# A change to a kernel

A Trainium2 kernel in Tile. Each change is traced through the code before it is run; then its result is given, and at the end why.

## The inputs

From the reference program:

~~~python
D_MODEL = 2048
BATCH = 1
SEQ = 512
DEPTH = 2
N_A_LAYERS = DEPTH // 2
N_B_LAYERS = DEPTH - N_A_LAYERS
SSM_WIDTH = D_MODEL // 2
SSM_GROUP = 16
SSM_GROUPS = SSM_WIDTH // SSM_GROUP
SSM_STATE = 64
DT_MIN = 0.001
DT_MAX = 0.1
N_HEADS = 16
HEAD_DIM = 128
N_KV_HEADS = 4
HEADS_PER_KV = N_HEADS // N_KV_HEADS
ATTN_WIDTH = N_HEADS * HEAD_DIM
KV_WIDTH = N_KV_HEADS * HEAD_DIM
N_BRANCH = 3
CMP_BLOCK = 32
CMP_STRIDE = 16
SEL_BLOCK = 64
N_SELECT = 16
WINDOW = 512
Q_BLOCK = 64
B_IN_WIDTH = ATTN_WIDTH * (1 + N_BRANCH) + N_BRANCH * N_HEADS
LN_EPS = 1e-5
DEEPNORM_ALPHA = (2 * DEPTH) ** 0.25
DEEPNORM_BETA = (8 * DEPTH) ** -0.25
MASK_VALUE = -1e30
FORCE_SCORE = 1e6
kernel_name = "yoco_s5_nsa_deepnorm_trunk"
~~~

The reference program's inputs, by name, type and shape:

~~~text
x: float32 [1, 512, 2048]
a_w_in: float32 [1, 2048, 2048]
a_lam_re: float32 [1, 64, 64]
a_lam_im: float32 [1, 64, 64]
a_log_dt: float32 [1, 64]
a_b_re: float32 [1, 64, 64, 16]
a_b_im: float32 [1, 64, 64, 16]
a_c_re: float32 [1, 64, 16, 64]
a_c_im: float32 [1, 64, 16, 64]
a_d: float32 [1, 1024]
a_w_glu: float32 [1, 1024, 1024]
a_b_glu: float32 [1, 1024]
a_w_out: float32 [1, 1024, 2048]
kv_w: float32 [2048, 3072]
cmp_pos_k: float32 [32, 128]
cmp_w1_k: float32 [4096, 128]
cmp_w2_k: float32 [128, 128]
cmp_pos_v: float32 [32, 128]
cmp_w1_v: float32 [4096, 128]
cmp_w2_v: float32 [128, 128]
b_w_in: float32 [1, 2048, 8240]
b_w_out: float32 [1, 2048, 2048]
ln_g: float32 [2, 2048]
ln_b: float32 [2, 2048]
~~~

## The kernel

This version passes the check below. Parts that the changes do not touch are left out, as marked.

~~~python
import math
from collections import deque
from contextlib import ExitStack
import numpy as np
import concourse.bass as bass
import concourse.tile as tile
from concourse import mybir
from concourse.masks import make_identity
F32 = mybir.dt.float32
F32R = mybir.dt.float32r
I32 = mybir.dt.int32
AF = mybir.ActivationFunctionType
OP = mybir.AluOpType
AX = mybir.AxisListType
PSUM = bass.MemoryType.PSUM
DRAM = bass.MemoryType.DRAM
T = 512
D = 2048
KD = D // 128
E = 1024
KE = E // 128
G = 64
GP = 8
L = 8
NCH = T // L
NH = 16
NKV = 4
ALPHA = 4.0 ** 0.25
LN_EPS = 1e-5
NEG = -1e30
MAGIC = 12582912.0
class Weights:
    RAW, HL = 3, 3
    def __init__(self, nc, pool, units):
        self.nc, self.pool, self.units = nc, pool, units
        self.extra, self.side, self.whole = {}, {}, set()
        self.pool_units = set()
        self.raw, self.hl = {}, {}
        self.nd = self.ns = 0
    def _dma(self):
        i = self.nd
        ap = self.units[i]
        t = self.pool.tile([128, 1024], F32, tag="wr", name="wr", bufs=self.RAW)
        n = ap.shape[1]
        self.nc.sync.dma_start(t[:, :n], ap)
        self.raw[i] = t
        self.nd += 1
    def _split(self):
# ... lines 49 to 51 left out
        if i in self.side:
            pool, k = self.side[i]
            t = pool.tile([128, k, 2 * (n // k)], F32R, name="wside")
# ... lines 55 to 62 left out
        hl = pool.tile([128, 2, 1024], F32R, tag="hl" + tag, name="hl", bufs=bufs)
        h, l = hl[:, 0], hl[:, 1]
        self.nc.scalar.copy(h[:, :n], r[:, :n])
        eng = self.nc.gpsimd if i in self.pool_units else self.nc.vector
        eng.tensor_tensor(l[:, :n], r[:, :n], h[:, :n].bitcast(F32), OP.subtract)
        self.hl[i] = hl if i in self.whole else (h, l)
        self.ns += 1
    def ahead(self, i, loads=RAW - 1):
        i = min(i, len(self.units) - 1)
        while self.ns <= i:
            while self.nd <= min(self.ns + loads, len(self.units) - 1):
                self._dma()
            self._split()
        while self.nd <= min(self.ns + loads, len(self.units) - 1):
            self._dma()
    def get(self, i, ahead=2, loads=RAW - 1):
        self.ahead(i + ahead, loads)
        return self.hl.pop(i)
class Background:
    def __init__(self, lanes, in_turn=False):
        self.order = (lambda i: i) if in_turn else (lambda i: self.ready[i])
        self.lanes = [deque() for _ in range(lanes)]
        self.ready = [0] * lanes
        self.now = 0
    def add(self, lane, gen):
        self.lanes[lane].append(gen)
    def advance(self, lane):
        q, ended = self.lanes[lane], False
        while q:
            try:
                gap = next(q[0])
            except StopIteration:
                q.popleft()
                ended = True
                continue
            if gap is False:
                return ended
            self.ready[lane] = self.now + (GAP if gap is None else gap)
            return True
        return ended
    def step(self):
        for lane in sorted(range(len(self.lanes)), key=self.order):
            if self.advance(lane):
                return True
        return False
    def tick(self, n=3, most=1):
        self.now += n
        for lane in sorted(range(len(self.lanes)), key=self.order):
            if self.ready[lane] <= self.now and self.advance(lane):
                most -= 1
                if not most:
                    return
    def drain(self):
        while self.step():
            pass
        assert not any(self.lanes)
GAP = 18
REST = 21
GS = (12, 24, 24, 24, 24, 21, 24)
GC = (18, 18, 18)
GV = (24, 24, 24, 24, 24, 24)
LANES = (0, 2, 3, 1)
TICK = (3, 1)
def emit(tc, A, out):
    nc = tc.nc
    V, S, P, PE, SP = nc.vector, nc.scalar, nc.gpsimd, nc.tensor, nc.sync
    units, index = [], {}
    def add_units(name, ap, lo=0):
        for i in range(ap.shape[0]):
            index[name, i] = len(units)
            units.append(ap[i])
    units += [A["w_in_a"][0][:, :512], A["w_in_a"][0][:, 512:]] + [A["w_in_a"][i] for i in range(1, 8)]
    for what in L0_TILES:
        index[what] = len(units)
        n = what[1] - 4 if what[0] == "u" else 4 + what[1]
        units += [A["w_in_b"][2 * n], A["w_in_b"][2 * n + 1]]
    add_units("w_glu", A["w_glu"])
    index["w_out"] = len(units)
    units += [A["w_out"][4 * cc + i] for cc, _ in OUT0 for i in range(4)]
    seq = layer1_sequence()
    for what in seq:
        index[what] = len(units)
        if what[0] == "gate":
            units.append(A["w_gate"][0])
        elif what[0] == "cmp":
            units.append(A["cmp_w1"][what[1], what[2]])
        else:
            ap = A["kv_w"] if what[0] == "kv" else A["b_w_in"]
            n = what[1] * NKV + what[2] if what[0] == "kv" else what[1] if what[0] == "q" \
                else NH + what[1] * NH + what[2]
            units += [ap[2 * n], ap[2 * n + 1]]
    index["b_w_out"] = len(units)
    units += [A["b_w_out"][8 * cc + i] for cc, _ in OUT1 for i in range(8)]
    with ExitStack() as top:
        const = top.enter_context(tc.tile_pool(name="const", reuse_waits="tile", bufs=1))
        wp = top.enter_context(tc.tile_pool(name="wp", reuse_waits="tile", bufs=1))
        xp = top.enter_context(tc.tile_pool(name="xp", reuse_waits="tile", bufs=1))
        dram = top.enter_context(tc.tile_pool(name="dram", bufs=1, space=DRAM))
        W = Weights(nc, wp, units)
        c = Core(tc, A, W, index, const, xp)
        c.scope, c.dram = top, dram
        sz_d = dram.tile([KE, 128, T], F32, name="sz_d")
        x1_d = dram.tile([4, 128, D], F32, name="x1_d")
        y_d = dram.tile([NH, 128, T], F32, name="y_d")
        with ExitStack() as sc:
            yh, yl, yscope = layer0_in(c, sc, sz_d)
        with yscope, ExitStack() as sc:
            xh, xl = project_out(c, sc, index["w_out"], OUT0, KE, yh, yl, lambda k: None, A["x"], A["ln_g"][0],
                                 A["ln_b"][0], x1_d, True)
        with ExitStack() as sc:
            y = layer1_in(c, sc, seq, xh, xl, y_d)
        with ExitStack() as sc:
            y.pool = sc.enter_context(tc.tile_pool(name="yr", reuse_waits="tile", bufs=5, side="right"))
            project_out(c, sc, index["b_w_out"], OUT1, NH, y.h, y.l, y.prep, x1_d, A["ln_g"][1], A["ln_b"][1], out, False)
class Core:
    def __init__(self, tc, A, W, index, const, xp):
        self.tc, self.nc, self.A, self.W, self.index, self.xp = tc, tc.nc, A, W, index, xp
        self.ident = const.tile([128, 128], F32, name="ident")
        make_identity(self.nc, self.ident)
    def mm3(self, o, sh, sl, mh, ml, start, stop):
        PE = self.nc.tensor
        PE.matmul(o, sh, mh, start=start, stop=False)
        PE.matmul(o, sh, ml, start=False, stop=False)
        PE.matmul(o, sl, mh, start=False, stop=stop)
    def split(self, src, h, l):
        self.nc.scalar.copy(h, src)
        self.nc.vector.tensor_tensor(l, src, h.bitcast(F32), OP.subtract)
def horner(V, out, x, c):
    V.tensor_scalar(out, x, c[-1], None, OP.mult)
    for k in range(len(c) - 2, -1, -1):
        V.scalar_tensor_tensor(out, out, c[k], x, OP.add, OP.mult)
def exp_f32(V, x, n, r, p, ni, out):
# ... lines 195 to 244 left out
def paced(gen, gap):
    for _ in gen:
        yield gap
PAD = 16 * (L - 1)
class S5:
    def __init__(self, c, sc, gT, bg):
        tc = c.tc
        self.bg, self.U = bg, {}
        self.u_d = c.dram.tile([8, GP, 16, L, NCH], F32, name="u_d")
        self.y_d = c.dram.tile([8, L, 16, GP, NCH], F32, name="ys_d")
        self.c, self.tc, self.nc, self.A, self.ident, self.gT = c, tc, tc.nc, c.A, c.ident, gT
        self.p1 = sc.enter_context(tc.tile_pool(name="s5p", reuse_waits="tile", bufs=1, side="right"))
        self.tb = sc.enter_context(tc.tile_pool(name="s5t", reuse_waits="tile", bufs=1, side="right"))
        self.ps = sc.enter_context(tc.tile_pool(name="s5ps", reuse_waits="tile", bufs=1, space=PSUM, side="right"))
        self.tab, self.raw, self.rot = {}, {}, {}
        self.summed = self.done = -1
        self.AC = None
        self.banks = False
        self.tri = self.p1.tile([128, L], F32, name="tri")
        self.nc.gpsimd.dma_start(self.tri, self.A["tri"])
        self.k_d = c.dram.tile([8, GP, PAD + 16 * 128], F32, name="k_d")
        zero = self.tb.tile([64, PAD], F32, tag="ta", name="zero")
        self.nc.vector.memset(zero, 0.0)
        self.nc.gpsimd.dma_start(self.k_d[:, :, :PAD].rearrange("t g n -> (t g) n"), zero)
    def load(self, ct):
        if ct >= 8 or ct in self.raw:
            return
        raw = self.tb.tile([128, 4, GP, 16], F32, tag="raw", name="raw", bufs=2)
        self.nc.gpsimd.dma_start(raw, self.A["bc"][ct])
        dk = self.tb.tile([16, GP, 16], F32, tag="dk", name="dk", bufs=2)
        self.nc.gpsimd.dma_start(dk, self.A["d"][ct].partition_broadcast(16))
        self.raw[ct] = raw, dk
    def params(self):
        nc, A, p1 = self.nc, self.A, self.p1
        V, S, P, SP = nc.vector, nc.scalar, nc.gpsimd, nc.sync
        scratch = self.tb.tile([128, 18, G], F32, tag="ta", name="scratch")
        pw = self.tb.tile([128, 17 * G], F32, tag="tb", name="pw")
        slot = iter(range(18))
        def new(nm):
            return scratch[:, next(slot)]
# ... lines 285 to 289 left out
        sg = p1.tile([128, 1], F32, name="sg")
# ... lines 291 to 307 left out
        X = pw[:, 512:].rearrange("p (g n) -> p g n", n=9)
        Y = p1.tile([128, G, 9], F32, name="Y")
        Xs = p1.tile([128, G, 9], F32, name="Xs")
# ... lines 311 to 323 left out
        cr = p1.tile([128, G], F32, name="cr")
        sci = p1.tile([128, G], F32, name="sci")
# ... lines 326 to 356 left out
        m8 = p1.tile([128, G], F32, name="m8")
# ... lines 358 to 362 left out
    def turns(self, cs, sn, c, u0, u1, u2, u3, d, e):
        P, p1 = self.nc.gpsimd, self.p1
        AC = p1.tile([128, 6, G], F32, name="AC")
        AS = p1.tile([128, 6, G], F32, name="AS")
        c0, s0 = cs, sn
        for j in range(1, 9):
            dc, ds_ = (AC[:, j - 3], AS[:, j - 3]) if j >= 3 else ((u0, u1) if j == 1 else (u2, u3))
            P.tensor_tensor(c, c0, s0, OP.subtract)
            P.tensor_tensor(d, c0, s0, OP.add)
# ... lines 372 to 388 left out
    def rotation(self, ct):
        P, tb = self.nc.gpsimd, self.tb
        gs = slice(ct * GP, ct * GP + GP)
        C, Sn = (tb.tile([128, GP, NCH], F32, tag=n, name=n, bufs=2) for n in ("C", "Sn"))
        t1 = tb.tile([128, GP, 32], F32, tag="rt1", name="rt1")
        t2 = tb.tile([128, GP, 32], F32, tag="rt2", name="rt2")
# ... lines 395 to 413 left out
    def tables(self, ct):
        nc, tb = self.nc, self.tb
        V, S, P, PE, SP = nc.vector, nc.scalar, nc.gpsimd, nc.tensor, nc.sync
        gs = slice(ct * GP, ct * GP + GP)
        t = {}
        def new(nm, shape, bufs=1, tag=None):
            t[nm] = tb.tile([128] + shape, F32, tag=tag or nm, name=nm, bufs=bufs)
            return t[nm]
# ... lines 422 to 439 left out
        kd = tb.tile([16, GP, 16], F32, tag="kd", name="kd")
# ... lines 441 to 458 left out
        kp = tb.tile([16, GP, L, 16], F32, tag="kp", name="kp")
        kps = self.ps.tile([16, GP * 128], F32, tag="y", name="kps")
        for g in range(GP):
            PE.matmul(kps[:, g * 128:g * 128 + 128], B1[:, g], W1[:, g, 0:8], start=True, stop=True)
        S.copy(kp, kps.rearrange("p (g j c) -> p g j c", g=GP, j=L))
        yield
# ... lines 465 to 475 left out
        for half in range(2):
            qps = self.ps.tile([128, 4, 128], F32, tag="tp", name="qps", bufs=2)
# ... lines 478 to 482 left out
    def bring(self, ct):
        SP = self.nc.sync
        yield 12
        while self.summed < ct - 2:
            yield False
        U = self.tb.tile([128, GP, NCH], F32, tag="U", name="U", bufs=2)
        SP.dma_start(U, self.u_d[ct].rearrange("g c s k -> (c s) g k"))
        self.U[ct] = U
        yield 2
    def land(self, ct):
        yield 12
        self.nc.sync.dma_start(self.gT[:, ct].rearrange("p (s k) -> p s k", s=L),
                                self.y_d[ct].rearrange("s c g k -> (c g) s k"))
        yield 12
        self.done = ct
        yield 2
    def apply(self, ct):
        nc, tb = self.nc, self.tb
        V, S, P, PE, SP = nc.vector, nc.scalar, nc.gpsimd, nc.tensor, nc.sync
        U, t = self.U.pop(ct), self.tab.pop(ct)
        C, Sn = self.rot.pop(ct)
        def swap(z, by):
            zs = tb.tile([128, GP, NCH], F32, tag="sw", name="sw")
            by.dma_start(zs[0:64], z[64:128])
            by.dma_start(zs[64:128], z[0:64])
            return zs
        s1 = self.ps.tile([128, GP, NCH], F32, tag="s1", name="s1", bufs=2)
        for g in range(GP):
            PE.matmul(s1[:, g], t["Bst"][:, g], U[:, g], start=True, stop=True)
        e1 = tb.tile([128, GP, NCH], F32, tag="e1", name="e1")
        e2 = tb.tile([128, GP, NCH], F32, tag="e2", name="e2")
        H = tb.tile([128, GP, NCH], F32, tag="H", name="H")
        S.copy(e2, s1)
        s2 = swap(e2, S)
        V.tensor_tensor(e1, s1, C, OP.mult)
        M8 = tb.tile([128, GP, NCH], F32, tag="M8", name="M8")
        V.memset(M8[:, :, 0:1], 0.0)
        S.copy(M8[:, :, 1:], self.m8[:, ct * GP:ct * GP + GP].unsqueeze(2).to_broadcast([128, GP, NCH - 1]))
        yield
        V.tensor_tensor(e2, s2, Sn, OP.mult)
        V.tensor_tensor(e1, e1, e2, OP.add)
        def fl(z):
            return z.rearrange("p g k -> p (g k)")
        V.tensor_tensor_scan(fl(H), fl(M8), fl(e1), 0.0, OP.mult, OP.add)
        Hs = swap(H, SP)
        n = NCH - 1
        V.memset(e1[:, :, 0:1], 0.0)
        V.tensor_tensor(e1[:, :, 1:], H[:, :, :n], C[:, :, :n], OP.mult)
        yield
        V.tensor_tensor(e2[:, :, 1:], Hs[:, :, :n], Sn[:, :, :n], OP.mult)
        V.tensor_tensor(e1[:, :, 1:], e1[:, :, 1:], e2[:, :, 1:], OP.subtract)
        yield
        ys = self.ps.tile([128, GP, NCH], F32, tag="s1", name="yps", bufs=2)
        for g in range(GP):
            PE.matmul(ys[:, g], t["Tz"][:, g].rearrange("p t c -> p (t c)"), U[:, g], start=True, stop=False)
            PE.matmul(ys[:, g], t["W1"][:, g, 1:9].rearrange("p t c -> p (t c)"), e1[:, g], start=False, stop=True)
        self.summed = ct
        gy = tb.tile([128, GP, NCH], F32, tag="gy", name="gy")
        S.activation(gy, ys, AF.Gelu_apprx_tanh)
        S.dma_start(self.y_d[ct].rearrange("s c g k -> (s c) g k"), gy)
        self.bg.add(2, self.land(ct))
        yield
    def chain(self):
        yield from paced(self.params(), PACE)
        t, p = self.tables(0), self.tables(1)
        n = 0
        for what in START:
            if what == "r":
                while self.AC is None:
                    yield False
                self.rotation(len(self.rot))
            elif what == "t":
                while n == 6 and not self.banks:
                    yield False
                next(t)
                n += 1
            elif what == "p":
                next(p)
            yield SLOT
        for ct in range(8):
            while ct not in self.U:
                yield False
            a = self.apply(ct)
            t = p
            p = self.tables(ct + 2) if ct < 6 else iter(())
            for what in CYCLE:
                if what == "r" and ct < 6:
                    self.rotation(ct + 2)
                elif what in "atp":
                    next({"a": a, "t": t, "p": p}[what], None)
                yield SLOT
XL_DVE = range(8, 16)
TPACE = 4
PACE = 10
UA = 0
SLOT = 3
START = "tttttttttrtppppr."
CYCLE = "att.ttarttapp...ppa"
L0_TILES = [("u", 4), ("z", 0), ("u", 5), ("z", 1), ("u", 6), ("z", 2), ("u", 7)] + [("z", n) for n in range(3, 8)]
def layer0_in(c, sc, sz_d):
    tc, nc, A, W, index, mm3, split = c.tc, c.nc, c.A, c.W, c.index, c.mm3, c.split
    V, S, P, PE, SP = nc.vector, nc.scalar, nc.gpsimd, nc.tensor, nc.sync
    xh = c.xp.tile([128, KD, T], F32R, tag="xh", name="xh")
    xl = c.xp.tile([128, KD, T], F32R, tag="xl", name="xl")
    left = ExitStack()
    g_p = left.enter_context(tc.tile_pool(name="gp", reuse_waits="tile", bufs=1))
    gT = g_p.tile([128, KE, T], F32, name="gT")
    pj = left.enter_context(tc.tile_pool(name="pj", reuse_waits="tile", bufs=2, space=PSUM))
    right = ExitStack()
    st = right.enter_context(tc.tile_pool(name="st", reuse_waits="tile", bufs=1, side="right"))
    bg = Background(3)
    s5 = S5(c, right, gT, bg)
    def z_out(n, ps):
        z = st.tile([128, T], F32, tag="z", name="z", bufs=2)
        S.activation(z, ps, AF.Tanh, scale=0.5)
        V.scalar_tensor_tensor(z, z, 1.0, ps, OP.add, OP.mult)
        SP.dma_start(sz_d[n], z)
    def u_out(n, ps):
        S.copy(gT[:, n].rearrange("p (s k) -> p s k", s=L), ps.rearrange("p (k s) -> p s k", s=L)[:, ::-1])
    def u_back(n):
        S.dma_start(s5.u_d[n].rearrange("g c s k -> (g c) (s k)"), gT[:, n])
        bg.add(1, s5.bring(n))
    spare = ("xr", "U", "U", "e1", "e2", "H")
    xr = {}
    def load_x(k):
        if k < KD:
            i = k % len(spare)
            pool = st if i == 0 else s5.tb
            xr[k] = pool.tile([128, T], F32, tag=spare[i], name="xr", bufs=spare.count(spare[i]))
            SP.dma_start(xr[k], A["xT"][k])
    bg.add(0, s5.chain())
    pss = [pj.tile([128, T], F32, tag="ps", name="ps") for _ in range(2)]
    pss += [s5.ps.tile([128, T], F32, tag="tp", name="ps", bufs=2) for _ in range(2)]
    load_x(0)
    W.ahead(0, 0)
    for k in (1, 2):
        load_x(k)
    for u, ks in enumerate([(0,), (1,)] + [(k, k + 1) for k in range(2, KD, 2)]):
        h, l = W.get(u, 0, 1)
        for k in ks:
            load_x(k + 3)
            x = xr.pop(k)
            S.copy(xh[:, k], x)
            (V if k in XL_DVE else P).tensor_tensor(xl[:, k], x, xh[:, k].bitcast(F32), OP.subtract)
            if k == ks[-1]:
                W.ahead(u + 1)
            for n in range(4):
                lo = 512 * (k - ks[0]) + 128 * n
                ns = slice(lo, lo + 128)
                mm3(pss[n], h[:, ns], l[:, ns], xh[:, k], xl[:, k], k == 0, k == KD - 1)
                bg.tick()
    for n in range(4):
        u_out(n, pss[n])
        if n == UA:
            W.ahead(10)
    for n in range(4):
        u_back(n)
    s5.banks = True
    for what in L0_TILES:
        ps = pj.tile([128, T], F32, tag="ps", name="ps")
        for u in range(2):
            h, l = W.get(index[what] + u)
            for k in range(8):
# ... lines 646 to 650 left out
        if what[0] == "u":
            u_out(n, ps)
            u_back(n)
        else:
            z_out(n, ps)
    def by_time(a):
        return a.rearrange("p (s k) -> p k s", s=L)
    gh = c.xp.tile([128, KE, T], F32R, tag="xh", name="gh")
    gl = c.xp.tile([128, KE, T], F32R, tag="xl", name="gl")
    pss, hls = [], []
    for n in range(2):
        pss.append(pj.tile([128, T], F32, tag="ps", name="ps"))
# ... lines 663 to 675 left out
    c.first = c.scope.enter_context(tc.tile_pool(name="first", reuse_waits="tile", bufs=1, side="right")).tile([128, 2, T], F32, name="first")
    yscope = ExitStack()
    y_p = yscope.enter_context(tc.tile_pool(name="yp", reuse_waits="tile", bufs=1, side="right"))
    yh = y_p.tile([128, KE, T], F32R, name="yh")
    yl = y_p.tile([128, KE, T], F32R, name="yl")
    gs = left.enter_context(tc.tile_pool(name="gst", reuse_waits="tile", bufs=2))
    bias = gs.tile([128, KE], F32, name="bias", bufs=1)
# ... lines 683 to 685 left out
    def load_z(n):
        if n < KE:
            zs[n] = gs.tile([128, T], F32, tag="z", name="z", bufs=3)
            SP.dma_start(zs[n], sz_d[n])
    load_z(0)
    load_z(1)
    for n in range(KE):
        load_z(n + 2)
        if n < 2:
            ps = pss[n]
        else:
            h, l = W.get(index["w_glu", n])
            ps = pj.tile([128, T], F32, tag="ps", name="ps")
            for k in range(KE):
                ks = slice(k * 128, k * 128 + 128)
                mm3(ps, h[:, ks], l[:, ks], gh[:, k], gl[:, k], k == 0, k == KE - 1)
        z = zs.pop(n)
        zk = z.rearrange("p (k s) -> p k s", s=L)
        V.scalar_tensor_tensor(zk, zk, 0.25, by_time(gT[:, n]), OP.mult, OP.mult)
        sig = gs.tile([128, T], F32, tag="sig", name="sig")
        S.activation(sig, ps, AF.Tanh, scale=0.5, bias=bias[:, n:n + 1])
        V.scalar_tensor_tensor(sig, sig, 1.0, z, OP.add, OP.mult)
        split(sig, yh[:, n], yl[:, n])
    left.close()
    return yh, yl, yscope
OUT0 = [(cc, (0, 1, 2, 3)) for cc in range(4)]
OUT1 = [(cc, (0, 1, 2, 3)) for cc in range(4)]
def project_out(c, sc, u0, steps, K, yh, yl, prep, x_res, ln_g, ln_b, x_out, turn):
    tc, nc, W, mm3, split, ident = c.tc, c.nc, c.W, c.mm3, c.split, c.ident
    V, S, P, PE, SP = nc.vector, nc.scalar, nc.gpsimd, nc.tensor, nc.sync
    st = sc.enter_context(tc.tile_pool(name="ost", reuse_waits="tile", bufs=1))
    pj = sc.enter_context(tc.tile_pool(name="opj", reuse_waits="tile", bufs=6, space=PSUM))
    pt = sc.enter_context(tc.tile_pool(name="opt", reuse_waits="tile", bufs=2, space=PSUM))
    n_u = K // 2
    u1 = u0 + len(steps) * n_u
    for i in range(2):
        W.extra[u1 - 4 + i] = (st, "x", 2)
        if turn:
            W.extra[u1 + 1 + i] = (st, "x", 2)
    gb = st.tile([128, D], F32, name="gb")
    bb = st.tile([128, D], F32, name="bb")
    P.dma_start(gb, ln_g.partition_broadcast(128))
    P.dma_start(bb, ln_b.partition_broadcast(128))
    v = st.tile([128, 4, D], F32, name="v")
    stats = st.tile([128, 4, 4, 6], F32, name="stats")
    mv = st.tile([128, 4, 2], F32, name="mv")
    rs = st.tile([128, 4, 3], F32, name="rs")
    eps = st.tile([128, 1], F32, name="eps")
    P.memset(eps, LN_EPS)
    if turn:
        W.pool_units.update(u1 + i for i in OPOOL)
    res = {}
    xq = [(cc, t) for cc, ts in steps for t in ts]
    def load_res():
        if xq:
            cc, t = xq.pop(0)
            xr = st.tile([128, 512], F32, tag="xr", name="xr", bufs=3)
            SP.dma_start(xr, x_res[t, :, cc * 512:cc * 512 + 512])
            res[cc, t] = xr
    for _ in range(3):
        load_res()
    def add(cc, t, ps):
        cs = slice(cc * 512, cc * 512 + 512)
        V.scalar_tensor_tensor(v[:, t, cs], res.pop((cc, t)), ALPHA, ps, OP.mult, OP.add)
        V.bn_stats(stats[:, t, cc], v[:, t, cs])
        load_res()
    if turn:
        xh = c.xp.tile([128, KD, T], F32R, tag="xh", name="x1h")
        xl = c.xp.tile([128, KD, T], F32R, tag="xl", name="x1l")
    turned = [0] * 4
    fg = FG[turn]
    def finish(t):
        V.bn_aggr(mv[:, t], stats[:, t])
        r, q, nb = (rs[:, t, i:i + 1] for i in range(3))
        S.activation(r, mv[:, t, 1:2], AF.Sqrt, bias=eps)
        vs, gs, bs = ([z[:, cc * 512:cc * 512 + 512] for cc in range(4)] for z in (v[:, t], gb, bb))
        how = LN_HOW[turn, t]
        late = []
        early = [cc for cc in range(4) if how[cc] != "p"]
        for i, cc in enumerate(early):
            V.scalar_tensor_tensor(vs[cc], vs[cc], mv[:, t, 0:1], gs[cc], OP.subtract, OP.mult)
            if i % 2:
                yield fg[0]
            if i == (3 if turn else 1):
                V.reciprocal(r, r)
                V.tensor_scalar(q, mv[:, t, 1:2], LN_EPS, r, OP.add, OP.mult)
                V.tensor_scalar(q, q, r, -0.5, OP.mult, OP.mult)
                V.tensor_scalar(r, q, 1.5, r, OP.add, OP.mult)
                if "p" in how:
                    V.tensor_scalar(nb, mv[:, t, 0:1], r, -1.0, OP.mult, OP.mult)
        for cc in sorted(range(4), key=lambda cc: "pmd".index(how[cc])):
            if how[cc] == "d":
                V.scalar_tensor_tensor(vs[cc], vs[cc], r, bs[cc], OP.mult, OP.add)
            elif how[cc] == "m":
                S.activation(vs[cc], vs[cc], AF.Copy, scale=r)
                P.tensor_tensor(vs[cc], vs[cc], bs[cc], OP.add)
            else:
                S.activation(vs[cc], vs[cc], AF.Identity, scale=r, bias=nb)
                P.tensor_tensor(vs[cc], vs[cc], gs[cc], OP.mult)
                P.tensor_tensor(vs[cc], vs[cc], bs[cc], OP.add)
            if not turn:
                o = x_out[t, :, cc * 512:cc * 512 + 512]
                if how[cc] == "d":
                    SP.dma_start(o, vs[cc])
                elif POUT:
                    P.dma_start(o, vs[cc])
                else:
                    late.append((o, vs[cc]))
            yield fg[1]
        if not turn:
            for o, z in late:
                SP.dma_start(o, z)
            return
        SP.dma_start(x_out[t], v[:, t])
        yield fg[2]
        ts = slice(t * 128, t * 128 + 128)
        for cc in range(4):
            tp = pt.tile([128, 4, 128], F32, name="tp")
            for i in range(4):
                PE.transpose(tp[:, i], vs[cc][:, i * 128:i * 128 + 128], ident)
            h, l = (z[:, 4 * cc:4 * cc + 4, ts] for z in (xh, xl))
            S.copy(h, tp)
            yield fg[3]
            V.tensor_tensor(l, tp, h.bitcast(F32), OP.subtract)
            turned[t] += 1
    bg = Background(4, True)
    def done(cc, t, ps):
        add(cc, t, ps)
        if cc == 3:
            bg.add(t, finish(t))
            bg.advance(t)
    for step, (cc, tiles) in enumerate(steps):
        us = u0 + step * n_u
        ps = {t: pj.tile([128, 512], F32, tag="ps", name="ps") for t in tiles}
        def part(u, t, h, l):
            for k2 in range(2):
                k = 2 * u + k2
                ks = slice(k2 * 512, k2 * 512 + 512)
                ts = slice(t * 128, t * 128 + 128)
                mm3(ps[t], yh[:, k, ts], yl[:, k, ts], h[:, ks], l[:, ks], k == 0, k == K - 1)
                bg.tick(3, 2)
        last = 4 if step == len(steps) - 1 else 0
        for u in range(n_u - last):
            if step == 0 and u == 2:
                S.activation(rs[:, 0, 0:1], eps, AF.Sqrt)
            if step == 0:
                for k in range(2 * u + 2 if u else 0, min(2 * u + 4, K)):
                    prep(k)
            h, l = W.get(us + u)
            for t in tiles:
                part(u, t, h, l)
        if last:
            hl = [W.get(u1 - 4 + i, 3 - i) for i in range(4)]
        for t in tiles:
            for i in range(last):
                part(n_u - 4 + i, t, *hl[i])
                if t == 3 and turn:
                    W.ahead(u1 + i)
            done(cc, t, ps[t])
    if not turn:
        bg.drain()
        return
    ps = [pj.tile([128, T], F32, tag="ps", name="ps") for _ in range(2)]
    hl = [W.get(u1 + i, 3 - i) for i in range(4)]
    for half in range(2):
        ts = slice(256 * half, 256 * half + 256)
        while min(turned[2 * half:2 * half + 2]) < 4:
            bg.step()
        for n in range(2):
            for kk in range(KD):
                h, l = hl[2 * n + kk // 8]
                ks = slice(kk % 8 * 128, kk % 8 * 128 + 128)
                mm3(ps[n][:, ts], h[:, ks], l[:, ks], xh[:, kk, ts], xl[:, kk, ts], kk == 0, kk == KD - 1)
                bg.tick(1.5)
    bg.drain()
    for n in range(2):
        S.copy(c.first[:, n], ps[n])
    return xh, xl
POUT = 0
FG = {True: (4, 3, 6, 3), False: (4, 3)}
LN_HOW = {(True, t): "mmmd" for t in range(4)} | {(False, t): "ppdd" for t in range(3)} | {(False, 3): "pddd"}
OPOOL = (0, 1, 2, 3)
TWO = 11
YOUT = 1
def layer1_sequence():
    def kv(c, g):
        return ("kv", c, g)
    seq = [kv(0, g) for g in range(NKV)] + [("gate",)]
    for i, w in enumerate([kv(1, 0), kv(1, 1), kv(1, 2), kv(1, 3)]):
        seq += [w, ("cmp", 0, i)]
    for i, w in enumerate([kv(2, 0), kv(3, 0), kv(4, 0), kv(5, 0)]):
        seq += [w, ("cmp", 1, i)]
    seq.append(("q", 0))
    for h in range(NH):
        if (h + 1) % 4 == 0 and h + 1 < NH:
            seq += [kv(c, (h + 1) // 4) for c in range(2, 6)]
        if h + 1 < NH and ("q", h + 1) not in seq:
            seq.append(("q", h + 1))
        if h >= TWO and h + 2 < NH:
            seq.append(("q", h + 2))
        seq += [("z", b, h) for b in range(3)]
    return seq
OFF = {3: 0, 2: 512, 1: 896}
SCORES = (
    ((1, 2), ((0, 384, 672),), ()),
    ((1,), ((1, 512, 800),), ()),
    ((1,), ((2, 512, 928),), ()),
    ((1,), ((3, 544, 1056),), (1,)),
    ((2,), ((3, 512, 544), (1, 256, 512)), (0,)),
    ((2,), ((2, 128, 512),), ()),
    ((2,), ((3, 0, 512),), (2,)),
)
class Attention:
    def __init__(self, c, sc, y_d):
        tc = c.tc
        self.c, self.tc, self.nc, self.A, self.ident, self.mm3, self.split = c, tc, c.nc, c.A, c.ident, c.mm3, c.split
        self.y_d = y_d
        self.st = sc.enter_context(tc.tile_pool(name="ast", reuse_waits="tile", bufs=1, side="right"))
        self.pp = sc.enter_context(tc.tile_pool(name="aps", reuse_waits="tile", bufs=1, space=PSUM, side="right"))
        nc, st = tc.nc, self.st
        V, P = nc.vector, nc.gpsimd
        self.causal = st.tile([128, 128], F32, name="causal")
        P.memset(self.causal, 0.0)
        P.affine_select(out=self.causal, in_=self.causal, pattern=[[-1, 128]], compare_op=OP.is_ge, fill=NEG,
                        base=0, channel_multiplier=1)
        self.cadd = st.tile([128, 4, 32], F32, name="cadd")
        self.cval = st.tile([128, 4, 32], F32, name="cval")
        for m, a, b in ((self.cadd, 0.0, NEG), (self.cval, 1.0, 0.0)):
            P.memset(m, a)
            P.affine_select(out=m, in_=m, pattern=[[128, 4], [-16, 32]], compare_op=OP.is_ge, fill=b,
                            base=-31, channel_multiplier=1)
        self.gate = st.tile([128, 4, 48], F32, name="gate")
        self.kc, self.cps, self.cw2 = {}, {}, {}
        self.kv, self.q, self.z, self.y = {}, {}, {}, {}
        self.kcmp = self.vcmp = None
        self.outs = [1, 0]
        self.keys, self.p, self.sums, self.pc = {}, {}, {}, {}
        self.scored, self.past_p, self.past_v = -1, {1: -1, 2: -1}, {}
        self.full_in, self.past_c = {1: -1, 2: -1}, -1
    def gates(self, gt):
        yield
        gps = self.pp.tile([128, 4, 96], F32, tag="pt", name="gps", bufs=2)
        for t in range(4):
            self.nc.tensor.transpose(gps[:, t], gt[:, t * 128:t * 128 + 128], self.ident[0:96, 0:96])
        self.nc.vector.tensor_copy(self.gate, gps[:, :, 0:48])
        self.nc.vector.tensor_tensor(self.gate, self.gate, gps[:, :, 48:96], OP.add)
        self.nc.scalar.activation(self.gate, self.gate, AF.Tanh, scale=0.5)
        self.nc.vector.tensor_scalar(self.gate, self.gate, 1.0, 0.25, OP.add, OP.mult)
        yield
    def need(self, cond):
        while not cond():
            yield False
    def kc_tiles(self, c, pool):
        V, S, P, SP = self.nc.vector, self.nc.scalar, self.nc.gpsimd, self.nc.sync
        self.cp = pool
        kh = pool.tile([128, 16, 130], F32R, tag=f"kch{c}", name="kch")
        kl = pool.tile([128, 16, 130], F32R, tag=f"kcl{c}", name="kcl")
        pos = pool.tile([128, 32], F32, tag=f"pos{c}", name="pos")
# ... lines 944 to 946 left out
        w2 = pool.tile([128, 128], F32, tag=f"w2{c}", name="w2")
        P.dma_start(w2, self.A["cmp_w2"][c])
        w2h = pool.tile([128, 128], F32R, tag=f"w2h{c}", name="w2h")
        w2l = pool.tile([128, 128], F32R, tag=f"w2l{c}", name="w2l")
# ... lines 951 to 953 left out
    def ready(self, what):
        if what[0] == "q":
            return what[1] < 3 or self.scored >= what[1] - 3
        if what[0] == "z":
            return what[2] < 2 or (what[1], what[2] - 2) not in self.z
        return what[1] < 2 or what[2] < 2 or self.past_v.get(what[2] - 2, 0) == 8
    def kc_in(self, c, g, ps):
        kh, kl = self.kc[c]
        self.split(ps.rearrange("p (m r) -> p r m", r=16),
                   *(z[:, :, 1:129].rearrange("p r (m g) -> p r m g", g=NKV)[:, :, :, g] for z in (kh, kl)))
    def compress(self, c, i, W, u):
        PE = self.nc.tensor
        kh, kl = self.kc[c]
        if i == 0:
            self.cps[c] = self.pp.tile([128, 2, 2, 128], F32, tag=f"o{c}", name="cps")
        hl = W.get(u)
        for jj in range(8):
# ... lines 971 to 976 left out
            if r == 15:
                both.reverse()
            for n, (d, a, b) in enumerate(both):
                PE.matmul(d, a, b, start=r == 0 and n == 0, stop=r == 15 and n == 1)
    def compress_end(self, c):
        V, S, P, PE = self.nc.vector, self.nc.scalar, self.nc.gpsimd, self.nc.tensor
        st, cp, mm3, split = self.st, self.cp, self.mm3, self.split
        o = self.cps.pop(c)
        a = cp.tile([126, 2, 128], F32, tag="ca", name="ca")
# ... lines 986 to 988 left out
        ap = self.pp.tile([128, 2, 126], F32, tag="pt", name="cap", bufs=2)
        for half in range(2):
            PE.transpose(ap[:, half], a[:, half], self.ident[0:126, 0:126])
        at = cp.tile([128, 126], F32, tag="cat", name="cat")
        b = cp.tile([128, 1], F32, tag="cb", name="cb")
        t = cp.tile([128, NKV, 32], F32, tag="ct", name="ct")
# ... lines 995 to 1000 left out
        th = cp.tile([128, NKV, 3, 32], F32R, tag="cth", name="cth")
        tl = cp.tile([128, NKV, 3, 32], F32R, tag="ctl", name="ctl")
        for z in range(3 if c else 1):
            split(t, th[:, :, z], tl[:, :, z])
        yield
        yield
        w2h, w2l = self.cw2[c]
        p2 = self.pp.tile([128, 4, 128], F32, tag="pt", name="p2", bufs=2)
        if c == 0:
            mm3(p2[:, 0], w2h, w2l, th[:, :, 0], tl[:, :, 0], True, True)
            kc = st.tile([128, NKV, 2, 32], F32R, name="kcmp")
            split(p2[:, 0].rearrange("p (g n) -> p g n", g=4), kc[:, :, 0], kc[:, :, 1])
# ... lines 1013 to 1015 left out
        else:
            for g in range(NKV):
                mm3(p2[0:96, g], th[:, g].rearrange("p z n -> p (z n)"), tl[:, g].rearrange("p z n -> p (z n)"),
                    w2h, w2l, True, True)
            vc = st.tile([96, NKV, 128], F32R, name="vcmp")
            S.copy(vc, p2[0:96])
# ... lines 1022 to 1024 left out
    def kcmp_in(self, g):
        if self.kcmp is not None:
            for z in range(2):
                self.nc.gpsimd.tensor_copy(self.keys[g][z][:, T:T + 32], self.kcmp[:, g, z])
    def kv_in(self, c, g, ps):
        st, S = self.st, self.nc.scalar
        if c % 2 == 0:
            if g not in self.keys:
                self.keys[g] = [st.tile([128, 2 * T + 32], F32R, tag=f"keys{z}", name="keys", bufs=2) for z in "hl"]
                self.kcmp_in(g)
            ps = ps.rearrange("p (i n) -> p i n", i=4)
            if c == 2:
                self.split(ps, *(k[:, T + 32:].rearrange("p (i n) -> p i n", i=4) for k in self.keys[g]))
            else:
                self.split(ps[:, ::-1], *(k[:, :T].rearrange("p (i n) -> p i n", i=4) for k in self.keys[g]))
            self.kv[c, g] = True
            return None
        vt = st.tile([128, T], F32, tag="vt", name="vt", bufs=2)
        S.copy(vt, ps)
        def turn():
            yield
            tp = self.pp.tile([128, 4, 128], F32, tag="pt", name="tp", bufs=2)
            for i in range(4):
                self.nc.tensor.transpose(tp[:, i], vt[:, i * 128:i * 128 + 128], self.ident)
            vh = st.tile([128, 4, 128], F32R, tag=f"vh{c}", name="vh", bufs=2)
            vl = st.tile([128, 4, 128], F32R, tag=f"vl{c}", name="vl", bufs=2)
            self.split(tp, vh, vl)
            self.kv[c, g] = (vh, vl)
            yield
        return turn()
    def q_in(self, h, ps):
        st = self.wk
        qh = st.tile([128, T], F32R, tag="qh", name="qh", bufs=3)
        ql = st.tile([128, T], F32R, tag="ql", name="ql", bufs=3)
        self.nc.scalar.activation(qh, ps, AF.Copy, scale=SCALE)
        self.nc.vector.scalar_tensor_tensor(ql, ps, SCALE, qh.bitcast(F32), OP.mult, OP.subtract)
        self.q[h] = (qh, ql)
    def z_in(self, b, h, ps):
        z = self.wk.tile([128, T], F32, tag=f"z{b}", name="z", bufs=2)
        self.nc.scalar.activation(z, ps, AF.Tanh, scale=0.5)
        self.nc.vector.scalar_tensor_tensor(z, z, 1.0, ps, OP.add, OP.mult)
        self.z[b, h] = z
    def add(self, b, h, o):
        V, P = self.nc.vector, self.nc.gpsimd
        z = self.z.pop((b, h))
        if h not in self.y:
            y = self.wk.tile([128, T], F32, tag="y", name="y", bufs=2)
# ... lines 1072 to 1078 left out
        if y[1] == 3:
            (P if YOUT else self.nc.sync).dma_start(self.y_d[h], y[0])
    def room(self, b, h):
        return (b, h) in self.z and self.turn(h)
    def turn(self, h):
        return h < 2 or self.y[h - 2][1] == 3
    def scores(self, h):
        V, S = self.nc.vector, self.nc.scalar
# ... lines 1087 to 1092 left out
        pc = st.tile([128, 4, 32], F32, tag="pc", name="pc", bufs=2)
        m = st.tile([128, 2, 4], F32, tag="m", name="m", bufs=2)
        for gap, (b, blocks, last) in zip(GS, SCORES):
            yield from self.need(lambda: all(self.past_p[i] >= h - len(b) for i in b))
            for i in b:
                if len(b) > 1:
                    if i == 1:
                        first = st.tile([128, 2, 128], F32, tag="p0", name="p0", bufs=2)
                    self.p[h, i] = {0: first[:, i - 1]}
                    self.sums[h, i] = st.tile([128, 4], F32, tag=f"r{i}", name="r", bufs=2)
                elif 1 not in self.p[h, i]:
                    p = st.tile([128, 1152], F32, tag=f"p{i}", name="p")
                    self.p[h, i].update({j: p[:, OFF[j]:OFF[j] + 128 * (j + 1)] for j in (1, 2, 3)})
            s = pp.tile([128, 512], F32, tag="s", name="s", bufs=2)
            at = 0
            for i, lo, hi in blocks:
                qs = slice(i * 128, i * 128 + 128)
                self.mm3(s[:, at:at + hi - lo], qh[:, qs], ql[:, qs], kh[:, lo:hi], kl[:, lo:hi], True, True)
                at += hi - lo
            at = 0
# ... lines 1113 to 1125 left out
            for i in last:
                if i:
                    self.full_in[i] = h
                else:
                    self.pc[h] = pc
            yield gap
        self.scored = h
    def exp(self, h, b, i, s, m):
        self.nc.vector.tensor_reduce(m[:, b - 1, i:i + 1], s, AX.X, OP.max, negate=True)
        self.nc.scalar.activation(self.p[h, b][i], s, AF.Exp, bias=m[:, b - 1, i:i + 1],
                                  accum_out=self.sums[h, b][:, i:i + 1])
    def cmp(self, h):
        V, S, P, PE, SP = self.nc.vector, self.nc.scalar, self.nc.gpsimd, self.nc.tensor, self.nc.sync
# ... lines 1139 to 1142 left out
        p3 = st.tile([128, 4, 3, 32], F32, tag="p3", name="p3")
        m = st.tile([128, 4], F32, tag="mc", name="mc")
        r = st.tile([128, 4], F32, tag="rc", name="rc")
# ... lines 1146 to 1159 left out
        tp = pp.tile([128, 512], F32, tag="pt", name="tp", bufs=2)
        for i in range(4):
            PE.transpose(tp[0:96, 128 * i:128 * i + 128], p3[:, i].rearrange("p z n -> p (z n)"), ident)
        ph = st.tile([96, 512], F32R, name="pch")
# ... lines 1164 to 1168 left out
        o = pp.tile([128, T], F32, tag=f"o{slot}", name="o")
        PE.matmul(o, self.vcmp[:, g], ph, start=True, stop=True)
        self.add(0, h, o)
        yield REST
        self.outs.append(slot)
    def full(self, h, b):
        V, S, P, PE, SP = self.nc.vector, self.nc.scalar, self.nc.gpsimd, self.nc.tensor, self.nc.sync
# ... lines 1176 to 1188 left out
        for j in range(5):
            if j < 4:
                n = 128 * (4 - j)
                tp = pp.tile([128, 512], F32, tag="pt", name="tp", bufs=2)
                for i in range(j, 4):
                    at = 128 * (j if b == 1 else i - j)
                    PE.transpose(tp[:, 128 * (i - j):128 * (i - j) + 128], p[i][:, at:at + 128], ident)
                ph = st.tile([128, 512], F32R, tag=f"ph{b}", name="ph", bufs=2)
                pl = st.tile([128, 512], F32R, tag=f"pl{b}", name="pl", bufs=2)
# ... lines 1198 to 1201 left out
            if j > 0:
                if o is None:
                    yield from self.need(lambda: self.outs and self.turn(h))
                    slot = self.outs.pop()
                    o = pp.tile([128, T], F32, tag=f"o{slot}", name="o")
# ... lines 1207 to 1214 left out
SCALE = 128.0 ** -0.5
def layer1_in(c, sc, seq, xh, xl, y_d):
    tc, nc, A, W, index, mm3, split = c.tc, c.nc, c.A, c.W, c.index, c.mm3, c.split
    V, S, P, PE, SP = nc.vector, nc.scalar, nc.gpsimd, nc.tensor, nc.sync
    pj = sc.enter_context(tc.tile_pool(name="pj1", reuse_waits="tile", bufs=2, space=PSUM))
# ... lines 1220 to 1223 left out
    cp = cscope.enter_context(tc.tile_pool(name="cmpp", reuse_waits="tile", bufs=1))
# ... lines 1225 to 1229 left out
    for what in seq[2:]:
        u0 = index[what]
        if what[0] == "gate":
            w = W.get(u0)
            ps = pj.tile([128, T], F32, tag="ps", name="ps")
            for k in range(KD):
                if k:
                    PE.matmul(ps[0:48], w[:, k - 1, 0:48], xl[:, k - 1], start=False, stop=False)
                if k == KD - 1:
                    PE.matmul(ps[0:48], w[:, k, 0:48], xl[:, k], start=False, stop=False)
                PE.matmul(ps[0:96], w[:, k], xh[:, k], start=k == 0, stop=k == KD - 1)
            gt = cp.tile([96, T], F32, name="gt")
# ... lines 1242 to 1251 left out
        ps = pj.tile([128, T], F32, tag="ps", name="ps")
# ... lines 1253 to 1259 left out
        if what == ("q", 0):
            bg.drain()
            cscope.close()
            at.wk = sc.enter_context(tc.tile_pool(name="awk", reuse_waits="tile", bufs=1))
# ... lines 1264 to 1275 left out
        elif what[0] == "q":
            at.q_in(what[1], ps)
            for lane, gen in zip(LANES, (at.cmp(what[1]), at.scores(what[1]), at.full(what[1], 1),
                                         at.full(what[1], 2))):
                bg.add(lane, gen)
        else:
            at.z_in(what[1], what[2], ps)
    bg.drain()
    return y
class Heads:
    def __init__(self, c, y_d, first):
        self.c, self.y_d, self.first, self.yr, self.pool = c, y_d, first, {}, None
        for k in range(4):
            self.load(k)
    def load(self, k):
        if k < NH:
            self.yr[k] = self.first.tile([128, T], F32, tag=("qh", "ql")[k % 2], name="yr", bufs=3) if k < 4 else \
                self.pool.tile([128, T], F32, tag="yr", name="yr")
            self.c.nc.sync.dma_start(self.yr[k], self.y_d[k])
    def begin(self):
        self.h = self.c.xp.tile([128, NH, T], F32R, tag="xh", name="y1h")
        self.l = self.c.xp.tile([128, NH, T], F32R, tag="xl", name="y1l")
        for k in range(2):
            self.split(k)
    def split(self, k):
        self.c.split(self.yr.pop(k), self.h[:, k], self.l[:, k])
    def prep(self, k):
        self.load(k + 4)
        if k >= 2:
            self.split(k)
def tiles_by_column(w):
    K, N = w.shape
    return np.ascontiguousarray(
        w.reshape(K // 1024, 8, 128, N // 128, 128).transpose(3, 0, 2, 1, 4)).reshape(-1, 128, 1024)
def tiles_by_row(w):
    K, N = w.shape
    return np.ascontiguousarray(
        w.reshape(K // 256, 2, 128, N // 512, 512).transpose(3, 0, 2, 1, 4)).reshape(-1, 128, 1024)
def layout(x, a_w_in, a_lam_re, a_lam_im, a_log_dt, a_b_re, a_b_im, a_c_re, a_c_im, a_d, a_w_glu, a_b_glu, a_w_out,
           kv_w, cmp_pos_k, cmp_w1_k, cmp_w2_k, cmp_pos_v, cmp_w1_v, cmp_w2_v, b_w_in, b_w_out, ln_g, ln_b):
    def both(p, q):
        return np.concatenate([p, q], 0)
# ... lines 1318 to 1347 left out
def build(nc, arrays):
    A = {n: nc.dram_tensor(n, a.shape, mybir.dt.from_np(a.dtype), kind="ExternalInput").ap()
         for n, a in arrays.items()}
    out = nc.dram_tensor("out", (4, 128, D), F32, kind="ExternalOutput").ap()
    with tile.TileContext(nc) as tc:
        with tc.manual_schedule():
            emit(tc, A, out)
def kernel(**inputs):
    import concourse.bacc as bacc
    from concourse.bass_utils import run_bass_kernel_spmd
    arrays = {n: np.ascontiguousarray(a) for n, a in
              layout(**{n: np.asarray(a) for n, a in inputs.items()}).items()}
    nc = bacc.Bacc("TRN2", target_bir_lowering=False, num_devices=1)
    build(nc, arrays)
    r = run_bass_kernel_spmd(nc, [arrays], core_ids=[0])
    return r.results[0]["out"].reshape(1, T, D)
~~~

## The check

Each version is built for the chip and then run in the instruction-level simulator with its race detector on. The run must end, and the outputs must be finite and agree with the reference within bounds. A version can fail by a data race, a semaphore race, a deadlock, NaN or inf, wrong values, a read of memory that it has not written, or a refusal by the build. The simulator fills memory that was never written with NaN and refuses most reads of bytes that still belong to an earlier tile. Tile gives a tile its slot at its first write; tiles of one tag take their slots in the order in which the code first writes them, while other ready work may be reordered; a deadlock over slots is found when the kernel is built.

## Change 1, to the kernel above

~~~diff
--- before.py
+++ after.py
@@ -571,7 +571,7 @@
                 elif what in "atp":
                     next({"a": a, "t": t, "p": p}[what], None)
                 yield SLOT
-XL_DVE = range(8, 16)
+XL_DVE = (0, 1, 8, 9, 10, 11, 12, 13, 14, 15)
 TPACE = 4
 PACE = 10
 UA = 0
@@ -862,8 +862,9 @@
         S.copy(c.first[:, n], ps[n])
     return xh, xl
 POUT = 0
-FG = {True: (4, 3, 6, 3), False: (4, 3)}
-LN_HOW = {(True, t): "mmmd" for t in range(4)} | {(False, t): "ppdd" for t in range(3)} | {(False, 3): "pddd"}
+FG = {True: (9, 3, 9, 6), False: (4, 3)}
+LN_HOW = {(True, t): how for t, how in enumerate(("pmmd", "mmpm", "ddmm", "ddpp"))} | \
+    {(False, t): how for t, how in enumerate(("ppdd", "ppdd", "ppdd", "pddd"))}
 OPOOL = (0, 1, 2, 3)
 TWO = 11
 YOUT = 1
~~~

### Trace

1. The diff, in order.
   - `XL_DVE` gains 0 and 1. In `layer0_in` this moves the subtract that writes `xl[:, 0]` and `xl[:, 1]` from `P` to `V`. Operands are `x` (tag "xr" or "U"), `xh[:, k]` and `xl[:, k]`, shapes unchanged.
   - `FG[True]` goes from `(4, 3, 6, 3)` to `(9, 3, 9, 6)`. These are the gaps yielded by `finish` to `bg` in the first `project_out`.
   - `LN_HOW[True, t]` goes from "mmmd" for all t to "pmmd", "mmpm", "ddmm", "ddpp". It touches `v`, `gb`, `bb`, and `rs` columns r, q, nb.
   - `LN_HOW[False, t]` is respelled: "ppdd" for t = 0..2 and "pddd" for t = 3, the same values as before.

2. `XL_DVE`. The line is `(V if k in XL_DVE else P).tensor_tensor(xl[:, k], x, xh[:, k].bitcast(F32), OP.subtract)`. For k = 0 and k = 1 the writer is now VectorE; k = 2..7 stay on `P`; k = 8..15 were on `V` already. All three operands are SBUF tiles starting at partition 0, so both inputs share a quadrant, which the Trainium skill's VectorE page asks for. The reader is `mm3(... xl[:, k] ...)`, issued later on TensorE, and the dependence follows from the tile accesses, whichever engine writes. The slot of `x` is reused by `load_x` six loads later, behind the same recorded read. Harmless.

3. `FG`. Can a larger gap strand a generator? `tick` requires `self.ready[lane] <= self.now`, so a larger gap only delays. The loop `while min(turned[2 * half:2 * half + 2]) < 4: bg.step()` uses `step`, which ignores `ready`. Each `finish` raises `turned[t]` four times, so 4 is reached; `bg.drain()` takes the rest. The matmuls on `xh`/`xl` for a half are written only after that loop, so the program order of writes before reads stays. What shifts is where among the matmuls the pieces of `finish` are issued.

4. `LN_HOW[True, 0]` = "pmmd", traced through `finish(0)` with `turn` True.
   - `early = [cc for cc in range(4) if how[cc] != "p"]` gives [1, 2, 3], length 3, so `i` runs 0, 1, 2.
   - Trip i = 0: subtract mean and multiply by g on `vs[1]`. Trip i = 1: the same on `vs[2]`, then `yield fg[0]` (9). Trip i = 2: the same on `vs[3]`.
   - The question is whether `if i == (3 if turn else 1):` is ever true. With `turn` True it needs i = 3, and the last i is 2. It never is.
   - That block holds `V.reciprocal(r, r)`, the three lines refining r through q, and `V.tensor_scalar(nb, mv[:, t, 0:1], r, -1.0, ...)`. None is issued for t = 0. Under the old "mmmd", `early` had four entries and i = 3 ran.

5. Who else writes nb? nb is `rs[:, 0, 2:3]`. `rs` is made by `st.tile([128, 4, 3], ...)` with no memset; the writes into it for t = 0 are `S.activation(rs[:, 0, 0:1], eps, AF.Sqrt)` at step 0, u = 2, and `S.activation(r, mv[:, t, 1:2], AF.Sqrt, bias=eps)`. Both hit column 0. Columns 1 and 2 of t = 0 have no writer.

6. Who reads it? `sorted(..., key=lambda cc: "pmd".index(how[cc]))` puts cc = 0 first. Its branch is `S.activation(vs[cc], vs[cc], AF.Identity, scale=r, bias=nb)`. The bias pointer reads 128 words of `rs` column 2 that this tile has never written. The bytes either are fresh NaN fill or hold contents of an earlier pool's tile; the read is illegal in both cases. This is on every schedule.

7. The other tiles. t = 1 "mmpm": `early` = [0, 1, 3], i stops at 2, same unwritten nb. t = 2 "ddmm": four entries, i = 3 runs, r is a reciprocal, no nb needed; it is correct. t = 3 "ddpp": `early` = [0, 1], i stops at 1, nb unwritten again. In addition, r for t = 0, 1, 3 remains the square root instead of its reciprocal, so "m" and "d" pieces would scale wrongly even with a finite nb.

8. `LN_HOW[False, t]`: "ppdd" has `early` = [2, 3] and i = 1 fires; "pddd" has three entries and i = 1 fires. The second projection is sound.

9. Weighing. The first fault met is the ScalarE read of `rs[:, 0, 2:3]` in `finish(0)`, certain and independent of order. NaN spreading through `vs[0]` would be its consequence, and the unreciprocated r a later value fault. The forecast is a read of never-written memory, with NaN in the output as the nearest alternative label.

Verdict before the run: it reads memory that it has not written, or goes out of bounds (chance of passing: 2 in 100).

### Result

The version read memory that it had not written, or went out of bounds.

~~~text
RuntimeError: Attempt to read data for sbuf tensor rs_2920 (id: 362) accessed memory that's potentially conflicting with
  - raw_1993 (line 272, 
~~~

## Trying a fix

Steps 4 to 6 found this: `rs_2920` is `rs`, and the read is `bias=nb` of the "p" piece. The message, cut after `raw_1993 (line 272,`, names the earlier `raw` tile whose bytes it meets. The `r`/`nb` block must follow the last early piece; this also mends t = 1 and 3.

~~~diff
--- before.py
+++ after.py
@@ -767,5 +767,5 @@
             if i % 2:
                 yield fg[0]
-            if i == (3 if turn else 1):
+            if i == (len(early) - 1 if turn else 1):
                 V.reciprocal(r, r)
                 V.tensor_scalar(q, mv[:, t, 1:2], LN_EPS, r, OP.add, OP.mult)
~~~

With `turn` True the block now runs at i = 2, 2, 3 and 1 for t = 0 to 3, so `r` is refined and `nb` written before any piece reads them. The second projection keeps i = 1. No tile or slot is added. What remains is a fault that the first one hid, from the new gaps in `FG` or the moved `xl` subtracts; both leave each write before its readers, so that weighs little. Chance of passing: 91 in 100.

The patched version passed the check.

The run confirms that the patched kernel builds and agrees with the reference; it was not run on a chip. The patch cures the fault: `nb` now has a writer before its read and `r` is inverted for all four `t`. It adds no order beyond that and gives up nothing of the change. The block need not follow the last early piece, as was said before the run: it must only come before the pieces that read `r` and `nb`, and in the second projection "pddd" runs it at i = 1, before the last of its three early pieces. The literal 1 for the second projection still leans on its table: a string with three "p" would skip the block there. No run tested the `FG` or `XL_DVE` hunk alone.

## Why change 1 failed

The rule comes from the check: most reads need a writer of the same tile issued before them, and the only writer of `nb` sits behind a trip count that the table decides. `rs` has no memset to cover a skipped block.

In the original kernel "mmmd" gave four entries and no "p", which protected the same condition.

By the code a chip would be harmed as well (not run): it would add stale bytes as bias and scale by a square root.

The trace in hindsight. The forecast was right, and steps 4 to 6 decided it.

Recounted: `early` lengths are 3, 3, 4 and 2 for the four strings, and both "ppdd" and "pddd" reach i = 1. The six-load slot reuse in step 2 also holds.

Step 6 left open whether the bytes were fresh fill or an earlier tile's; the message settles the latter. Step 7's second fault, `r` left as a square root, follows from the code but no run showed it alone; the patched version lacks it, since its condition fires for all four strings. The deciding steps rest on no left-out line.

To carry over. When a change edits a table that filters a loop's list, recount the list for every entry and check that a constant trip number inside the loop is still reached, since the writes it guards may feed later reads.
